# A change to a kernel

A Trainium2 kernel in raw Bass. Each change is traced through the code before it is run; then its result is given, and at the end why.

## The inputs

From the reference program:

~~~python
D_MODEL = 1024
BATCH = 1
SEQ = 256
DEPTH = 2
DEC_BATCH = 8
DEC_SEQ = 8
PAST_LEN = 2048
PAGE_SIZE = 128
D_MIX = 2 * D_MODEL
HG_WIDTH = D_MIX // 2
HG_KDIM = 128
HG_HEADS = HG_WIDTH // HG_KDIM
HG_VDIM = HG_WIDTH // HG_HEADS
HG_CHUNK = 32
LB_FLOOR = 1e-30
M_DINNER = D_MIX - HG_WIDTH
M_HEADDIM = 64
M_HEADS = M_DINNER // M_HEADDIM
M_DSTATE = 128
M_GROUPS = 2
CONV_W = 4
CONV_DIM = M_DINNER + 2 * M_GROUPS * M_DSTATE
M_CHUNK = 64
DT_MIN = 0.001
DT_MAX = 0.1
D_FF = 2816
EPS = 1e-6
PROJ_SIZES = (HG_HEADS * HG_KDIM, HG_HEADS * HG_KDIM, HG_HEADS * HG_VDIM, HG_HEADS * HG_VDIM, M_DINNER, CONV_DIM, M_HEADS)
D_PROJ = sum(PROJ_SIZES)
PROJ_SPLITS = tuple(int(s) for s in np.cumsum(PROJ_SIZES)[:-1])
kernel_name = "hymba_hgrn2_mamba2_macaron_step"
_drawn_inputs = setup_inputs
def setup_inputs(seed: int = 0) -> dict:
    key = jax.random.key(seed)
    ks = jax.random.split(key, 24)
    f32 = jnp.float32
    def nrm(k, shape, fan):
        return jax.random.normal(k, shape, f32) * (fan ** -0.5)
    def gauss(k, shape, s=1.0):
        return jax.random.normal(k, shape, f32) * s
    dt = jnp.exp(jax.random.uniform(ks[9], (DEPTH, M_HEADS), f32) * (math.log(DT_MAX) - math.log(DT_MIN)) + math.log(DT_MIN))
    return {
        "x_prompt": gauss(ks[0], (BATCH, SEQ, D_MODEL)),
        "x_sample": gauss(ks[1], (DEC_BATCH, DEC_SEQ, D_MODEL)),
        "state_hgrn": gauss(ks[2], (DEPTH, DEC_BATCH, HG_HEADS, HG_KDIM, HG_VDIM), 0.5),
        "state_ssm": gauss(ks[3], (DEPTH, DEC_BATCH, M_HEADS, M_HEADDIM, M_DSTATE), 0.5),
        "state_conv": gauss(ks[4], (DEPTH, DEC_BATCH, CONV_W - 1, CONV_DIM)),
        "w_in": nrm(ks[5], (DEPTH, D_MODEL, D_PROJ), D_MODEL),
        "hg_lb_logits": gauss(ks[6], (DEPTH, HG_HEADS * HG_KDIM)),
        "conv_w": nrm(ks[7], (DEPTH, CONV_W, CONV_DIM), CONV_W),
        "conv_b": gauss(ks[8], (DEPTH, CONV_DIM), 0.02),
        "dt_bias": dt + jnp.log(-jnp.expm1(-dt)),
        "a_log": jnp.log(jax.random.uniform(ks[10], (DEPTH, M_HEADS), f32, minval=1.0, maxval=16.0)),
        "d_skip": 1.0 + gauss(ks[11], (DEPTH, M_HEADS), 0.1),
        "hg_norm_w": 1.0 + gauss(ks[12], (DEPTH, HG_WIDTH), 0.05),
        "ssm_norm_w": 1.0 + gauss(ks[13], (DEPTH, M_DINNER), 0.05),
        "w_out": nrm(ks[14], (DEPTH, D_MIX, D_MODEL), D_MIX),
        "ffn1_w_gate": nrm(ks[15], (DEPTH, D_MODEL, D_FF), D_MODEL),
        "ffn1_w_up": nrm(ks[16], (DEPTH, D_MODEL, D_FF), D_MODEL),
        "ffn1_w_down": nrm(ks[17], (DEPTH, D_FF, D_MODEL), D_FF),
        "ffn2_w_gate": nrm(ks[18], (DEPTH, D_MODEL, D_FF), D_MODEL),
        "ffn2_w_up": nrm(ks[19], (DEPTH, D_MODEL, D_FF), D_MODEL),
        "ffn2_w_down": nrm(ks[20], (DEPTH, D_FF, D_MODEL), D_FF),
        "norm_gain": 1.0 + gauss(ks[21], (DEPTH, 6, D_MODEL), 0.05),
    }
def setup_inputs(seed=0):
    import zlib
    import numpy as np
    out = dict(_drawn_inputs(seed))
    spreads = {}
    factors = {}
    for name, (base, spread) in spreads.items():
        noise = np.random.default_rng([zlib.crc32(name.encode()), seed]).standard_normal(out[name].shape)
        drawn = base * np.exp(spread * noise) if base else spread * noise
        out[name] = __import__('jax').numpy.asarray(drawn.astype(out[name].dtype))
    for name, factor in factors.items():
        out[name] = (out[name] * factor).astype(out[name].dtype)
    return out
~~~

## The kernel

This version passes the check below. Parts that the changes do not touch are left out, as marked.

~~~python
from contextlib import ExitStack
import concourse.bass as bass
from concourse import mybir
F32 = mybir.dt.float32
F32R = mybir.dt.float32r
I32 = mybir.dt.int32
U8 = mybir.dt.uint8
ACT = mybir.ActivationFunctionType
ALU = mybir.AluOpType
ds = bass.ds
P = 128
LAYERS = 2
D = 1024
DT_ = D // P
SEQ = 256
NB, SL = 8, 8
NS = NB * SL
T = SEQ + NS
FF = 2816
FT = FF // P
KD = 128
HH_ = 8
HG = 4
MH, HD = 16, 64
PAIRS = MH // 2
CT = 12
CW = 4
PADP = CW - 1 + SEQ
PADS = CW - 1 + SL
# ... lines 30 to 53 left out
TILES = ((0, 128), (128, 128), (256, 64))
TURNS = (0, 2, 1)
# ... lines 56 to 61 left out
    def __init__(self, ctx, nc, name, per_layer, before=0):
        self.sem = ctx.enter_context(nc.semaphore(name))
        self.per_layer, self.before = per_layer, before
    def after(self, l, n):
        return l * self.per_layer + (n + self.before)
# ... lines 67 to 69 left out
def build(nc, a, o, ctx):
    base = (nc.sbuf_base + 31) // 32 * 32
    top = nc.sbuf_usable_end
    def place(name, shape, dtype, at):
        size = 4 if dtype in (F32, F32R, I32) else 1
        n = size
        for s in shape[1:]:
            n *= s
        assert at + n <= top, (name, at + n, top)
        return nc.alloc_sbuf_tensor_at(name, shape, dtype, offset=at), (at + n + 31) // 32 * 32
    at = base
    X, at = place("X", [P, DT_, T], F32, at)
    at_xh = at
    XH, at = place("XH", [P, DT_, T], F32R, at)
    at_xl = at
    XL, at = place("XL", [P, DT_, T], F32R, at)
    at_hh = at
    HH, at = place("HH", [P, FT, T], F32R, at)
    at_hl = at
    HL, at = place("HL", [P, FT, T], F32R, at)
    RAW, at = place("RAW", [P, 2, UNIT], F32, at)
    WH, at = place("WH", [P, 2, UNIT], F32R, at)
    WL, at = place("WL", [P, 2, UNIT], F32R, at)
    IDENT, at = place("IDENT", [P, P], F32, at)
    ONES, at = place("ONES", [P, P], F32, at)
    TRI, at = place("TRI", [P, P], F32, at)
    USTR, at = place("USTR", [P, P], F32, at)
    TRI8, at = place("TRI8", [NS, NS], F32, at)
    USTR8, at = place("USTR8", [NS, NS], F32, at)
    TRI8P, at = place("TRI8P", [NS, P], F32, at)
    MASK, at = place("MASK", [P, 8, P], U8, at)
    BLK4, at = place("BLK4", [NS, NB // 2], F32, at)
    SEL, at = place("SEL", [P, HG, P], F32, at)
    PALL, at = place("PALL", [P, LAYERS, C_END], F32, at)
    PAR, at = place("PAR", [P, C_END], F32, at)
    EPST, at = place("EPST", [P, 1], F32, at)
    FREE, at = place("FREE", [P, 1], F32, at)
    FREEV, at = place("FREEV", [P, 1], F32, at)
    at_cumt = at
    CUMT, at = place("CUMT", [32 + MH, T], F32, at)
    DTR, _ = place("DTR", [P, T], F32, at_cumt)
    RINV, at = place("RINV", [P, T], F32, at)
    WDT, at = place("WDT", [P, DT_, 32], F32, at)
    DSEL, at = place("DSEL", [P, MH], F32, at)
    DTT, at = place("DTT", [P, 3, MH], F32, at)
    DTW, at = place("DTW", [P, 5, 3, MH], F32, at)
    AT, at = place("AT", [P, 3, MH], F32, at)
    REM, at = place("REM", [P, 4, MH], F32, at)
    CUMS, at = place("CUMS", [P, 3, MH], F32, at)
# ... lines 119 to 130 left out
    IBK, e = place("IBK", [NS, NB], I32, e)
    FB, e = place("FB", [NS, 2, NB], F32, e)
# ... lines 133 to 147 left out
    VF1, _ = place("VF1", [P, HG, T], F32, at_hl + 12 * T * 4)
    GO1, _ = place("GO1", [P, HG, T], F32, at_hl + 4 * T * 4)
    SUF, e = place("SUF", [P, HG, T], F32, e)
    at_w = e
    W, e = place("W", [P, 2, HG, T], F32, e)
    SQO, _ = place("SQO", [P, HG, T], F32, at_w)
    FS, _ = place("FS", [P, HG, T], F32, at_w)
    RTO, _ = place("RTO", [P, T], F32, at_w + HG * T * 4)
    QM, _ = place("QM", [P, 2, HG, P], F32, e)
    VF0, e = place("VF0", [P, HG, T], F32, e)
# ... lines 158 to 164 stand in the diff
    VM, e = place("VM", [NS, NB // 2, KD], F32, e)
    YT, e = place("YT", [P, 2, KD], F32, e)
    tail = 16 * T * 4
    SIN0, e0 = place("SIN0", [P, NB, KD], F32, at_hh + tail)
    SIN1, e1 = place("SIN1", [P, NB, KD], F32, at_hl + tail)
    S1, e0 = place("S1", [P, HG, KD], F32, e0)
    S2, e1 = place("S2", [P, HG, KD], F32, e1)
    assert e0 <= at_hl and e1 <= at_hl + FT * T * 4
    at_xb = arena
    XB, e = place("XB", [P, CT, XBW], F32, arena)
# ... lines 175 to 182 left out
    XC, e = place("XC", [P, CT, T], F32, e)
    Z, _ = place("Z", [P, PAIRS, T], F32, at_hl + 8 * T * 4)
    at_dtx = e
    DTX, e = place("DTX", [P, 3, MH * HD], F32, e)
    BTOK, ebt = place("BTOK", [P, 3, 2 * P], F32, e)
# ... lines 188 to 192 left out
    SIN2, e6 = place("SIN2", [P, NB, KD], F32, at_acc)
    WXB, e6 = place("WXB", [P, MH * HD], F32, e6)
    assert e6 <= at_acc + 2 * 4 * XBW * 4
    SIN = (SIN0, SIN1, SIN2)
    HSIN2 = [place(f"HSIN2{g}", [P, NB, KD], F32, at_hh + (4, 12)[g] * T * 4)[0] for g in range(2)]
    HSIN = [(SIN0, SIN1, s) for s in HSIN2]
    CO, eco = place("CO", [27, CT * P], F32, at_hh + 8 * T * 4)
    CM, eco = place("CM", [P, 2, 2, P], F32, eco)
    BMK, eco = place("BMK", [NS, NB // 2, P], F32, eco)
    assert eco <= at_hh + tail
    WX, e3 = place("WX", [P, 3, MH * HD], F32, at_xb)
# ... lines 204 to 210 stand in the diff
    YX, e4 = place("YX", [P, 2, 2, HD], F32, at_xh)
    SP, e4 = place("SP", [P, 2, P], F32, e4)
    assert e4 <= at_xl
    HTS, e5 = place("HTS", [P, NB, P], F32, at_xl)
    assert e5 <= at_hh
    SQS, _ = place("SQS", [P, PAIRS, T], F32, at_xb)
    PS = ctx.enter_context(nc.psum_tensor("PS", [P, 8, 512], F32))
    def gain(l, i, k):
        return PALL[:, l, C_GAIN + 8 * i + k:C_GAIN + 8 * i + k + 1]
    def col(c):
        return PAR[:, c:c + 1]
    def sig(name, per_layer=0, before=0):
        return Signal(ctx, nc, name, per_layer, before)
# ... lines 224 to 249 left out
    x_ready = sig("x_ready", 24, 3)
    gr_ready = sig("gr_ready", FT)
    sg_ready = sig("sg_ready", FT)
    sr_ready = sig("sr_ready", FT)
    h_ready = sig("h_ready", FT, 2)
    hh_ready = sig("hh_ready", FT)
    hl_ready = sig("hl_ready", FT)
    fsig_ready = sig("fsig_ready", 2 + 4)
    fk_ready = sig("fk_ready", 2 * 8)
    q_ready = sig("q_ready", 1 + 2)
    q_first = sig("q_first", 1)
# ... lines 261 to 266 stand in the diff
    picked = sig("picked", 2 * 8)
    vturn_ready = sig("vturn_ready", 2 * 3)
    vtok_ready = sig("vtok_ready", 2 * 3)
    kturn_ready = sig("kturn_ready", 2 * 3)
    ktok_ready = sig("ktok_ready", 2 * 3)
    sp1_ready = sig("sp1_ready", 2)
    s1_ready = sig("s1_ready", 2)
    sp2_ready = sig("sp2_ready", 2)
    s2_ready = sig("s2_ready", 2)
    s2_stored = sig("s2_stored", 2 * 16, 16)
    hs_in = tuple(sig(f"hs_in{s}", 2 * 16 * n) for s, n in enumerate(SLOT_HEADS))
# ... lines 278 to 313 left out
    xb_ready = sig("xb_ready", 12)
    z_ready = sig("z_ready", 4)
    acc_ready = sig("acc_ready", CT)
    tap_ready = sig("tap_ready", 3 * CT)
    xc_ready = sig("xc_ready", 6)
    cs_ready = sig("cs_ready", 2)
    csturn_ready = sig("csturn_ready", 1)
    co_ready = sig("co_ready", 1)
    co_stored = sig("co_stored", 32)
    xturn_ready = sig("xturn_ready", 3)
# ... lines 324 to 329 stand in the diff
    ht1p_ready = sig("ht1p_ready", 1)
    ht1_ready = sig("ht1_ready", 1)
    span_ready = sig("span_ready", 2 * PAIRS)
    seg_ready = sig("seg_ready", PAIRS)
    e_ready = sig("e_ready", 4 * PAIRS)
    st_ready = sig("st_ready", 2 * PAIRS)
    ms_in = tuple(sig(f"ms_in{s}", 16 * n) for s, n in enumerate((3, 3, 2)))
    ms_stored = tuple(sig(f"ms_stored{s}", 16 * n, 16) for s, n in enumerate((3, 3, 2)))
    hts_turned = sig("hts_turned", PAIRS)
    hts_ready = sig("hts_ready", PAIRS)
    y_ready = sig("y_ready", PAIRS)
    cm_ready = sig("cm_ready", 3)
    ecx_ready = sig("ecx_ready", 1)
    yx_raw = sig("yx_raw", PAIRS)
    yx_ready = sig("yx_ready", 4 * PAIRS)
    ydone = sig("ydone", PAIRS)
    tri8p_step = sig("tri8p_step")
    supd_ready = sig("supd_ready", PAIRS)
    sdecayed = sig("sdecayed", PAIRS)
    spn_ready = sig("spn_ready", PAIRS)
    ssm_new = sig("ssm_new", PAIRS)
# ... lines 351 to 357 left out
    ysn_ready = sig("ysn_ready", PAIRS)
# ... lines 359 to 369 left out
    def _(sp):
        sp.dma_start(XROW[:, 0:2, :], a["x_prompt"][0].rearrange("(n p) d -> p n d", p=P)).then_inc(x_rows_in.sem, 16)
        sp.dma_start(XROW[0:NS, 2, :], a["x_sample"].rearrange("b t d -> (b t) d")).then_inc(x_rows_in.sem, 16)
# ... lines 373 to 395 left out
        def ssm_states_out(l, i):
            sp.wait_ge(spn_ready.sem, spn_ready.after(l, i + 1))
# ... lines 398 to 402 left out
        for l in range(LAYERS):
# ... lines 404 to 420 left out
            for i in range(PAIRS):
                ssm_states_out(l, i)
                if i + 3 < PAIRS:
# ... lines 424 to 430 left out
        for c in range(4):
# ... lines 432 to 434 left out
            sp.dma_start(o["y_sample"].rearrange("b t d -> (b t) d")[:, d], YROW[0:NS, 2, d]).then_inc(y_stored.sem, 16)
        sp.wait_ge(y_stored.sem, 128)
    @block.gpsimd
    def _(pool):
        nc.gpsimd.iota(IT[:], pattern=[[1, P]], base=0, channel_multiplier=0).then_inc(iota_done.sem, 1)
        nc.gpsimd.iota(IS[:], pattern=[[0, P]], base=0, channel_multiplier=1).then_inc(iota_done.sem, 1)
        nc.gpsimd.iota(IBK[:], pattern=[[-SL, NB]], base=0, channel_multiplier=1).then_inc(iota_done.sem, 1)
        nc.gpsimd.memset(WDT[:, :, MH:32], 0.0).then_inc(wdt_zero.sem, 1)
        pool.wait_ge(const_step.sem, 8)
        nc.gpsimd.tensor_tensor(DSEL[:], IDENT[:, 0:MH], IDENT[:, 32:32 + MH], ALU.add).then_inc(dsel_ready.sem, 1)
        for j in (2, 3):
            pool.wait_ge(dsel_ready.sem, j - 1)
            nc.gpsimd.tensor_tensor(DSEL[:], DSEL[:], IDENT[:, 32 * j:32 * j + MH], ALU.add).then_inc(dsel_ready.sem, 1)
        def blocked(src, n):
            return (src.rearrange("p (o v) -> p o v", o=1).broadcast_to([NS, NB // 2, n]),
                    BLK4[:].rearrange("p (b o) -> p b o", o=1).broadcast_to([NS, NB // 2, n]))
        def parted_queries(l, g):
# ... lines 452 to 454 left out
            for r in range(2):
                c = slice(SL * r, SL * r + SL)
                nc.gpsimd.tensor_copy(
                    QM[:, r].rearrange("p h (j c) -> p h j c", c=32)[:, :, :, c],
                    W[:, 0, :, SEQ:T].rearrange("p h (j c) -> p h j c", c=2 * SL)[:, :, :, c]).then_inc(qm_ready.sem, 1)
        def hgrn(l, g):
            if g == 0:
                pool.wait_ge(unit_done.sem, unit_done.after(l, U_IN + 1))
                pool.wait_ge(ohl_ready.sem, ohl_ready.after(l, 0))
            else:
                pool.wait_ge(w_ready.sem, w_ready.after(l, 16))
            one = ONES[:, 0:1].rearrange("p (a b) -> p a b", a=1).broadcast_to([P, HG, T])
# ... lines 467 to 472 stand in the diff
                    pool.wait_ge(upd_ready.sem, upd_ready.after(l, g * 4 + h))
                if g == 1 and h == 0:
                    pool.wait_ge(ohl_ready.sem, ohl_ready.after(l, 1))
                nc.gpsimd.tensor_tensor(VM[:], *blocked(VTOK[0:NS, 2, h * KD:(h + 1) * KD], KD),
                                        ALU.mult).then_inc(vm_ready.sem, 1)
                if h == 0:
                    parted_queries(l, g)
                if g == 1 and h == 0:
                    nc.gpsimd.memset(XB[:, :, 0:CW - 1], 0.0).then_inc(zeros_ready.sem, 1)
                pool.wait_ge(qs_ready.sem, qs_ready.after(l, g * 4 + h + 1))
                s = HSIN[g][h % 3]
                nc.gpsimd.tensor_tensor(
                    s[:], s[:],
                    PROJ[g][0][:, h, SEQ + SL - 1:T:SL].rearrange("p (b o) -> p b o", o=1).broadcast_to([P, NB, KD]),
                    ALU.mult).then_inc(decayed.sem, 1)
        def blocked_keys(g):
            nc.gpsimd.tensor_tensor(
                BMK[:], BTOK[0:NS, 2, g * P:(g + 1) * P].rearrange("p (o v) -> p o v", o=1).broadcast_to([NS, NB // 2, P]),
                BLK4[:].rearrange("p (b o) -> p b o", o=1).broadcast_to([NS, NB // 2, P]), ALU.mult).then_inc(bmk_ready.sem, 1)
        def mamba(l):
            pool.wait_ge(xb_ready.sem, xb_ready.after(l, 12))
            pool.wait_ge(upd_ready.sem, upd_ready.after(l, 8))
            nc.gpsimd.tensor_tensor(CS[:, :, 0:3], XB[:, :, SEQ:PADP],
                                    ONES[:, 0:1].rearrange("p (a b) -> p a b", a=1).broadcast_to([P, CT, 3]),
                                    ALU.mult).then_inc(cs_ready.sem, 1)
            nc.gpsimd.tensor_copy(
                CS[:, :, 3:27].rearrange("p c (b j) -> p c b j", j=3),
                XB[:, :, PADP:].rearrange("p c (b j) -> p c b j", j=PADS)[:, :, :, SL:]).then_inc(cs_ready.sem, 1)
            pool.wait_ge(hs_stored[2].sem, hs_stored[2].after(l, 32))
            nc.gpsimd.memset(CM[:], 0.0).then_inc(cm_ready.sem, 1)
            pool.wait_ge(cm_ready.sem, cm_ready.after(l, 1))
            pool.wait_ge(rem_ready.sem, rem_ready.after(l, 3))
            pool.wait_ge(xc_ready.sem, xc_ready.after(l, 6))
            for r in range(2):
                c = slice(SL * r, SL * r + SL)
# ... lines 508 to 513 stand in the diff
                nc.gpsimd.tensor_tensor(
                    WX[0:tn, n, :].rearrange("p (h d) -> p h d", d=HD),
                    DTX[0:tn, n, :].rearrange("p (h d) -> p h d", d=HD),
                    REM[0:tn, n, :].rearrange("p (h o) -> p h o", o=1).broadcast_to([tn, MH, HD]),
                    ALU.mult).then_inc(wx_ready.sem, 1)
                if j == 0:
                    nc.gpsimd.tensor_tensor(
                        WXB[:].rearrange("p (h d) -> p h d", d=HD), DTX[:, 0, :].rearrange("p (h d) -> p h d", d=HD),
                        REM[:, 3, :].rearrange("p (h o) -> p h o", o=1).broadcast_to([P, MH, HD]), ALU.mult).then_inc(wx_ready.sem, 1)
                if j == 1:
                    pool.wait_ge(btok_ready.sem, btok_ready.after(l, 2))
                    blocked_keys(0)
            for i in range(PAIRS):
# ... lines 527 to 529 left out
                nc.gpsimd.tensor_tensor(
                    s[:], s[:],
                    DEC[:, i % 2].rearrange("p (b o) -> p b o", o=1).broadcast_to([P, NB, P]),
# ... lines 533 to 536 left out
        def ffn(l, f):
            def pair(j, par):
                pool.wait_ge(sg_ready.sem, sg_ready.after(l, j) + 1)
                nc.gpsimd.tensor_tensor(SR[:, par], SG[:, par],
                                        RINV[:].rearrange("p (o t) -> p o t", o=1).broadcast_to([P, 2, T]),
# ... lines 542 to 553 left out
    def _(act):
# ... lines 555 to 579 left out
        for n in (0, 2):
            t0, tn = TILES[n]
            act.wait_ge(x_turned.sem, n + 1)
            copy(X[:, :, t0:t0 + tn],
                 PS[:, 2 * n:2 * n + 2, :].rearrange("p b (k t) -> p (b k) t", t=P)[:, :, 0:tn]).then_inc(x_ready.sem, 1)
        act.wait_ge(lb_step.sem, 3)
        nc.scalar.activation(LBW[:, 3:5], LBW[:, 3:5], ACT.Exp).then_inc(lb_exp.sem, 1)
        nc.scalar.activation(PALL[:, :, C_A:C_A + MH], PS[:, 7, PROWC_AT + 2 * MH:PROWC_AT + 4 * MH].rearrange("p (l h) -> p l h", h=MH),
                             ACT.Exp).then_inc(lb_exp.sem, 1)
# ... lines 589 to 591 left out
        def inverse_root(l, n, to, ps):
# ... lines 593 to 595 left out
            nc.scalar.activation(RINV[:], RINV[:], ACT.Exp, scale=-0.5).then_inc(rinv_ready.sem, 1)
# ... lines 597 to 680 left out
        def conv_input(l, j):
# ... lines 682 to 685 left out
            copy(XB[:, 2 * j:2 * j + 2, CW - 1:PADP], PS[:, 6:8, 0:SEQ]).then_inc(xb_ready.sem, 1)
            copy(XB[:, 2 * j:2 * j + 2, PADP:].rearrange("p c (b j) -> p c b j", j=PADS)[:, :, :, CW - 1:],
                 PS[:, 6:8, SEQ:T].rearrange("p c (b j) -> p c b j", j=SL)).then_inc(xb_ready.sem, 1)
            split_hi(l, ahead(u))
        def values(l, g):
            for j, n in enumerate(TURNS):
                tn = TILES[n][1]
                act.wait_ge(vturn_ready.sem, vturn_ready.after(l, g * 3 + j + 1))
                copy(VTOK[0:tn, n, :], PS[0:tn, 4 + j % 2, :]).then_inc(vtok_ready.sem, 1)
# ... lines 695 to 703 left out
        def conv_silu(l, q):
            act.wait_ge(tap_ready.sem, tap_ready.after(l, 12 * q + 12))
            nc.scalar.activation(XC[:, 4 * q:4 * q + 4, 0:SEQ], ACC[q][:, :, 0:SEQ], ACT.Silu).then_inc(xc_ready.sem, 1)
            nc.scalar.activation(
                XC[:, 4 * q:4 * q + 4, SEQ:].rearrange("p c (b j) -> p c b j", j=SL),
                ACC[q][:, :, PADP:].rearrange("p c (b j) -> p c b j", j=PADS)[:, :, :, 0:SL], ACT.Silu).then_inc(xc_ready.sem, 1)
# ... lines 710 to 715 left out
        def hgrn(l, g):
# ... lines 717 to 760 left out
            nc.scalar.activation(RTO[:], RTO[:], ACT.Exp, scale=-0.5).then_inc(orinv_ready.sem, 1)
# ... lines 762 to 773 left out
        def softplus(l):
            nc.scalar.preload_act_table_set("natural_log_exp_and_others")
            for f in range(2):
                for r, n in ROWS:
                    if f == 0:
                        act.wait_ge(dt_step.sem, dt_step.after(l, 4))
                        nc.scalar.activation(DTW[r, 2, n], DTW[r, 1, n], ACT.Exp).then_inc(dt_exp.sem, 1)
# ... lines 781 to 783 left out
        def mamba(l):
# ... lines 785 to 788 left out
            for k, (r, n) in enumerate(ROWS):
                nc.scalar.activation(REM[r, n], PS[r, 1, 0:48].rearrange("p (n h) -> p n h", h=MH)[:, n], ACT.Exp).then_inc(rem_ready.sem, 1)
            nc.scalar.activation(REM[:, 3], PS[:, 1, 48:64], ACT.Exp).then_inc(rem_ready.sem, 1)
            nc.scalar.activation(ECX[:], PS[:, 1, 80:144].rearrange("p (n c) -> p n c", c=32)[:, :, 0:MH], ACT.Exp).then_inc(ecx_ready.sem, 1)
# ... lines 793 to 797 left out
            gate(l, 2)
            act.wait_ge(xc_ready.sem, xc_ready.after(l, 4))
            conv_silu(l, 2)
            act.wait_ge(hs_stored[2].sem, hs_stored[2].after(l, 32))
            act.wait_ge(csturn_ready.sem, csturn_ready.after(l, 1))
            copy(CO[:].rearrange("p (b c) -> p b c", b=3), PS[0:27, 0:3, :]).then_inc(co_ready.sem, 1)
            act.wait_ge(co_ready.sem, co_ready.after(l, 1))
            act.dma_start(o["conv_prompt"][ds(l, 1), 0].rearrange("o j c -> (o j) c"), CO[0:3, :]).then_inc(co_stored.sem, 16)
            act.dma_start(o["conv_sample"][ds(l, 1)].rearrange("o b j c -> (o b j) c"), CO[3:27, :]).then_inc(co_stored.sem, 16)
            def decays(i):
                act.wait_ge(span_ready.sem, span_ready.after(l, 2 * i + 1))
# ... lines 809 to 815 stand in the diff
                for h in range(2):
                    r = slice(HD * h, HD * h + HD)
                    nc.scalar.activation(DEC[r, i % 2], PS[r, 4 + h, SEQ + SL - 1:T:SL], ACT.Exp).then_inc(e_ready.sem, 1)
            def tokens(j):
                n = TURNS[j]
                tn = TILES[n][1]
                act.wait_ge(xturn_ready.sem, xturn_ready.after(l, j + 1))
                copy(BTOK[0:tn, n, :], PS[0:tn, 5 if j == 1 else 2, 0:2 * P]).then_inc(btok_ready.sem, 1)
            decays(0)
            tokens(0)
            nc.scalar.preload_act_table_set("silu_and_others")
# ... lines 827 to 832 left out
            copy(HT1[:].rearrange("p (g c) -> p g c", g=2), PS[:, 4:6, :]).then_inc(ht1_ready.sem, 1)
            nc.scalar.preload_act_table_set("exp_and_others")
            act.wait_ge(ecx_ready.sem, ecx_ready.after(l, 1))
            for i in range(PAIRS):
# ... lines 837 to 841 left out
                if i:
                    act.wait_ge(y_ready.sem, y_ready.after(l, i))
                for s in range(2):
                    for h in range(2):
                        c = P * s + HD * h
                        copy(YX[:, s, h], PS[:, 1, c:c + HD], ECX[:, s, 2 * i + h:2 * i + h + 1]).then_inc(yx_ready.sem, 1)
                act.wait_ge(sp_stored[i % 2].sem, sp_stored[i % 2].after(l, i // 2 * 16))
                copy(SP[:, i % 2], PS[:, 1, 2 * P:3 * P]).then_inc(spn_ready.sem, 1)
                if i + 1 < PAIRS:
# ... lines 851 to 865 left out
            nc.scalar.activation(SQS[:, 0:2], SQS[:, 0:2], ACT.Exp, scale=-0.5).then_inc(srinv_ready.sem, 1)
# ... lines 867 to 894 left out
        for c in range(4):
# ... lines 896 to 898 left out
            copy(YROW[0:NS, 2, d], PS[0:NS, 2 * c + 1, 0:2 * P]).then_inc(yout_ready.sem, 1)
    @block.vector
    def _(dve):
        V = nc.vector
# ... lines 903 to 923 left out
        V.tensor_scalar(IDENT[:], FIT[:], 0.0, None, ALU.is_equal).then_inc(const_step.sem, 1)
# ... lines 925 to 927 left out
        V.scalar_tensor_tensor(TRI8[:], FIX[0:NS, 0:NS], 8.0, TRI[0:NS, 0:NS], ALU.is_lt, ALU.mult).then_inc(const_step.sem, 1)
        V.scalar_tensor_tensor(USTR8[:], FIX[0:NS, 0:NS], 8.0, USTR[0:NS, 0:NS], ALU.is_lt, ALU.mult).then_inc(const_step.sem, 1)
# ... lines 930 to 932 left out
        V.tensor_copy(TRI8P[:].rearrange("p (j c) -> p j c", c=32)[:, :, 0:2 * SL],
                      TRI8[:].rearrange("p (j c) -> p j c", c=2 * SL)).then_inc(tri8p_step.sem, 1)
# ... lines 935 to 937 left out
        V.tensor_copy(MASK[:, 0], IDENT[:]).then_inc(const_step.sem, 1)
        V.tensor_tensor(MASK[:, 1:8], FGE[:, 0:7], FGE[:, 1:8], ALU.subtract).then_inc(const_step.sem, 1)
        V.tensor_scalar(FB[:, 0], IBK[:], 0.0, None, ALU.is_ge).then_inc(const_step.sem, 1)
        V.tensor_scalar(FB[:, 1], IBK[:], float(SL), None, ALU.is_ge).then_inc(const_step.sem, 1)
# ... lines 942 to 947 left out
        t0, tn = TILES[1]
        dve.wait_ge(x_turned.sem, 2)
        V.tensor_copy(X[:, :, t0:t0 + tn],
# ... lines 951 to 958 left out
        for h in range(2):
            r = slice(HD * h, HD * h + HD)
            V.tensor_copy(PALL[r, :, C_DSK:C_DSK + PAIRS], pc[r, 2, :, h::2]).then_inc(params_done.sem, 1)
# ... lines 962 to 1038 left out
        def ffn(l, f, up, down):
            def pair(j, par, hl, gate, up_):
# ... lines 1041 to 1043 left out
                V.tensor_tensor(SG[:, par], PS[:, 4 * par:4 * par + 2, 0:T],
                                RINV[:].rearrange("p (o t) -> p o t", o=1).broadcast_to([P, 2, T]), ALU.mult).then_inc(gr_ready.sem, 1)
# ... lines 1046 to 1064 left out
        def halves(buf, m):
            if m <= 4:
                v = buf.rearrange("p h t -> p (h t)").rearrange("p (n two m) -> p n two m", two=2, m=m)
                return v[:, :, 0, :], v[:, :, 1, :]
            v = buf[:, :, 0:SEQ].rearrange("p h (n two m) -> p h n two m", two=2, m=m)
            return v[:, :, :, 0, :], v[:, :, :, 1, :]
        def last(half, m):
            return (half[:, :, m - 1:m] if len(half.shape) == 3 else half[:, :, :, m - 1:m]).broadcast_to(list(half.shape))
        def pick(l, g, i):
            b = 3 * (i % 2)
            for n in range(2):
# ... lines 1076 to 1082 stand in the diff
            pre, kf = PROJ[g][0:2]
            dve.wait_ge(fsig_ready.sem, fsig_ready.after(l, g * 4 + 2))
            for h in range(HG):
                w = [col(g * 4 + (b + h)) for b in (C_OML, C_LBF)]
                V.tensor_scalar(pre[:, h], pre[:, h], w[0], w[1], ALU.mult, ALU.add).then_inc(fk_ready.sem, 1)
                V.tensor_scalar(kf[:, h], kf[:, h], w[0], None, ALU.mult).then_inc(fk_ready.sem, 1)
        def older_tap(l, q, j):
            for c in range(4):
                k = 4 * q + c
                if j == 0:
                    dve.wait_ge(acc_ready.sem, acc_ready.after(l, k + 1))
# ... lines 1094 to 1097 left out
        def first_weighted(l, g):
            pre, kf, qf = PROJ[g][0:3]
            dve.wait_ge(hgz_ready.sem, hgz_ready.after(l, g * 3 + 3))
# ... lines 1101 to 1107 left out
        def hgrn(l, g):
# ... lines 1109 to 1142 left out
            for h in range(HG):
                q = V.scalar_tensor_tensor(S2[:, h], S1[:, h], PRE[:, h, SEQ - 1:SEQ], PS[:, 5, h * KD:(h + 1) * KD], ALU.mult, ALU.add)
# ... lines 1145 to 1176 left out
        def first_projected(l):
            dve.wait_ge(dtp_ready.sem, dtp_ready.after(l, 1))
            V.tensor_copy(DTR[:], PS[:, 7, 0:T]).then_inc(dtr_ready.sem, 1)
            for c in range(2):
                V.tensor_tensor(FS[:, 2 * c:2 * c + 2], PS[:, 2 * c:2 * c + 2, 0:T],
                                RINV[:].rearrange("p (o t) -> p o t", o=1).broadcast_to([P, 2, T]), ALU.mult).then_inc(fs_ready.sem, 1)
        def dt_first(l):
            dve.wait_ge(dturn_ready.sem, dturn_ready.after(l, 1))
            for r, n in ROWS:
                V.tensor_tensor(DTW[r, 0, n], PS[r, 0, T:T + 48].rearrange("p (n h) -> p n h", h=MH)[:, n],
                                PAR[r, C_DTB:C_DTB + MH].rearrange("p (o h) -> p o h", o=1).broadcast_to([r.stop, n.stop - n.start, MH]),
# ... lines 1188 to 1191 left out
        def dt_rest(l):
# ... lines 1193 to 1199 left out
            step(4, lambda r, n: V.reciprocal(DTW[r, 4, n], DTW[r, 4, n]))
            step(5, lambda r, n: V.tensor_tensor(DTW[r, 3, n], DTW[r, 3, n], DTW[r, 4, n], ALU.mult))
            step(6, lambda r, n: V.scalar_tensor_tensor(DTW[r, 3, n], DTW[r, 1, n], 0.0, DTW[r, 3, n], ALU.is_equal, ALU.add))
            step(7, lambda r, n: V.tensor_tensor(DTW[r, 3, n], DTW[r, 3, n], DTW[r, 2, n], ALU.mult))
            step(8, lambda r, n: V.scalar_tensor_tensor(DTT[r, n], DTW[r, 0, n], 0.0, DTW[r, 3, n], ALU.max, ALU.add))
            step(9, lambda r, n: V.tensor_tensor(
                AT[r, n], DTT[r, n],
                PAR[r, C_A:C_A + MH].rearrange("p (o h) -> p o h", o=1).broadcast_to([r.stop, n.stop - n.start, MH]), ALU.mult))
        def spans(l, i):
            dve.wait_ge(seg_ready.sem, seg_ready.after(l, i + 1))
# ... lines 1210 to 1219 stand in the diff
        def mamba(l):
            for q in (1, 2):
                for j in range(3):
                    older_tap(l, q, j)
                split_lo(l, ahead(unit(U_IN + 22 + q)))
            spans(l, 0)
            for j, n in enumerate(TURNS):
                tn = TILES[n][1]
                dve.wait_ge(xturn_ready.sem, xturn_ready.after(l, j + 1))
                b = 3 if j == 1 else 0
                V.tensor_tensor(DTX[0:tn, n, :].rearrange("p (h d) -> p h d", d=HD),
                                PS[0:tn, b:b + 2, :].rearrange("p b (h d) -> p (b h) d", d=HD),
                                DTT[0:tn, n, :].rearrange("p (h o) -> p h o", o=1).broadcast_to([tn, MH, HD]),
                                ALU.mult).then_inc(dtx_ready.sem, 1)
            for j, n in enumerate(TURNS):
                tn = TILES[n][1]
                dve.wait_ge(g_ready.sem, g_ready.after(l, 2 if j == 2 else 1))
                tri = TRI if n < 2 else TRI8
                b, c = ((6, 0), (6, 2 * P), (7, 0))[j]
                V.tensor_tensor(GM[0:tn, n, :, 0:tn], PS[0:tn, b, c:c + 2 * P].rearrange("p (g t) -> p g t", g=2)[:, :, 0:tn],
                                tri[:].rearrange("p (o t) -> p o t", o=1).broadcast_to([tn, 2, tn]), ALU.mult).then_inc(gm_ready.sem, 1)
            dve.wait_ge(gm_ready.sem, gm_ready.after(l, 3))
            def weigh(i):
                g = i // 4
                dve.wait_ge(e_ready.sem, e_ready.after(l, 4 * i + 1))
# ... lines 1245 to 1251 stand in the diff
                if i + 1 < PAIRS:
                    spans(l, i + 1)
                dve.wait_ge(sdecayed.sem, sdecayed.after(l, i + 1))
                dve.wait_ge(supd_ready.sem, supd_ready.after(l, i + 1))
                s = SIN[i % 3][:].rearrange("p (c b) n -> p c (b n)", c=2)
                V.tensor_tensor(s, s, PS[:, 2:4, :], ALU.add).then_inc(ssm_new.sem, 1)
                if i + 1 < PAIRS:
                    weigh(i + 1)
                if i == 3:
                    split_lo(l, ahead(unit(U_IN + 25)))
                dve.wait_ge(y_ready.sem, y_ready.after(l, i + 1))
                V.scalar_tensor_tensor(XC[:, i], XC[:, i], col(C_DSK + i), PS[:, 0, 0:T], ALU.mult, ALU.add).then_inc(ydone.sem, 1)
            dve.wait_ge(z_ready.sem, z_ready.after(l, 4))
            dve.wait_ge(ydone.sem, ydone.after(l, PAIRS))
            for g in range(2):
                V.tensor_tensor(Z[:, 4 * g:4 * g + 4], XC[:, 4 * g:4 * g + 4], Z[:, 4 * g:4 * g + 4], ALU.mult).then_inc(yz_ready.sem, 1)
# ... lines 1268 to 1278 left out
            for k in range(PAIRS):
# ... lines 1280 to 1286 left out
        for l in range(LAYERS):
# ... lines 1288 to 1297 left out
            for c in range(8):
                if c == 1:
                    first_projected(l)
                if c == 2:
                    u = unit(U_IN + 2)
                    dve.wait_ge(unit_done.sem, unit_done.after(l, u[1]) + 1)
                    V.scalar_tensor_tensor(QF0[:, 0:2], PS[:, 4:6, 0:T], QSCALE,
                                           RINV[:].rearrange("p (o t) -> p o t", o=1).broadcast_to([P, 2, T]), ALU.mult, ALU.mult
# ... lines 1306 to 1323 left out
    def _(pe):
        pe.wait_ge(consts_done.sem, 1)
        pe.wait_ge(x_rows_in.sem, 32)
        for n, (t0, tn) in enumerate(TILES):
            for k in range(DT_):
                c = (k % 4) * P
                q = pe.transpose(PS[:, 2 * n + k // 4, c:c + tn], XROW[0:tn, n, k * P:(k + 1) * P], IDENT[0:tn, 0:tn])
            q.then_inc(x_turned.sem, 1)
        pe.wait_ge(params_in.sem, 16 * 9)
        for l in range(LAYERS):
            pe.transpose(PS[:, 6, l * NROW_A:(l + 1) * NROW_A], PROWA[:, l, :], IDENT[0:NROW_A, 0:NROW_A])
            pe.transpose(PS[:, 7, l * 48:(l + 1) * 48], PROWB[:, l, :], IDENT[0:48, 0:48])
# ... lines 1336 to 1426 left out
        def scores(l, g, i):
            b = 3 * (i % 2)
            lhs, rhs = (PROJ[g][1][:], PROJ[g][2][:]) if i == 0 else (W[:, i % 2], W[:, i % 2])
            for n, (t0, tn) in enumerate(TILES if i < 4 else TILES[:2]):
                for h in range(HG):
                    q = pe.matmul(PS[0:tn, b + n, h * tn:(h + 1) * tn], lhs[:, h, t0:t0 + tn], rhs[:, h, t0:t0 + tn],
                                  start=True, stop=True)
            q.then_inc(score_ready.sem, 1)
        def turn(src, n, bank, sem):
            t0, tn = TILES[n]
            for h in range(HG):
                q = pe.transpose(PS[0:tn, bank, h * KD:(h + 1) * KD], src[:, h, t0:t0 + tn], IDENT[:])
            q.then_inc(sem.sem, 1)
        def first_heads(l):
            for c in range(8):
                if c == 3:
# ... lines 1443 to 1446 left out
                    for n, (t0, tn) in enumerate(TILES):
                        q = pe.matmul(PS[0:tn, 0, T + n * MH:T + (n + 1) * MH], DTR[:, t0:t0 + tn], DSEL[:], start=True, stop=True)
# ... lines 1449 to 1474 left out
        def hgrn(l, g):
# ... lines 1476 to 1510 left out
            if g == 1:
                for c in range(3):
                    q = pe.transpose(PS[:, 5, c * 96:(c + 1) * 96], CROW[:, c * P:(c + 1) * P], IDENT[0:96, 0:96])
# ... lines 1514 to 1520 left out
            for n, s in enumerate((sp1_ready, sp2_ready)):
                pe.wait_ge(ktok_ready.sem, ktok_ready.after(l, g * 3 + 2 * n + 1))
                if g == 1:
                    pe.wait_ge(pads_ready.sem, pads_ready.after(l, 3))
                for h in range(HG):
                    c = slice(h * KD, (h + 1) * KD)
                    q = pe.matmul(PS[:, 4 + n, c], KTOK[:, n, c], VTOK[:, n, c], start=True, stop=True)
                q.then_inc(s.sem, 1)
            pe.wait_ge(s1_ready.sem, s1_ready.after(l, g + 1))
            for h in range(HG):
                c = slice(h * KD, (h + 1) * KD)
                s = h % 3
                pe.wait_ge(hs_in[s].sem, hs_in[s].after(l, 16 * (g * SLOT_HEADS[s] + h // 3 + 1)))
# ... lines 1534 to 1540 stand in the diff
                    for j in range(4):
                        p = slice(32 * j, 32 * j + 32)
                        q = pe.matmul(PS[p, h, T:T + P], QM[:, r, h, p], HSIN[g][s][:, 2 * j + r], start=False, stop=(r == 1),
                                      skip_group_check=True)
                q.then_inc(qs_ready.sem, 1)
                pe.wait_ge(vm_ready.sem, vm_ready.after(l, g * 4 + h + 1))
                if h:
                    pe.wait_ge(snew_ready.sem, snew_ready.after(l, g * 4 + h))
                else:
                    pe.wait_ge(s2_ready.sem, s2_ready.after(l, g + 1))
                for b in range(2):
# ... lines 1552 to 1556 left out
                pe.matmul(PS[:, h, SEQ:T].rearrange("p (j c) -> p j c", c=2 * SL), YT[:, h % 2],
                          IDENT[:].rearrange("p (j c) -> p j c", c=32)[:, :, 0:2 * SL], start=False, stop=True,
                          skip_group_check=True).then_inc(o_ready.sem, 1)
# ... lines 1560 to 1573 left out
        def mamba(l):
# ... lines 1575 to 1578 left out
            for n, (t0, tn) in enumerate(TILES):
# ... lines 1580 to 1583 left out
            for n, (t0, tn) in enumerate(TILES):
                tri = TRI if n < 2 else TRI8
                pe.matmul(PS[0:tn, 1, (4 + n) * MH:(5 + n) * MH], tri[:], AT[0:tn, n, :], start=True, stop=True)
                for r in range(2):
                    q = pe.matmul(PS[32 * r:32 * r + MH, 0, t0:t0 + tn], AT[0:tn, n, :], tri[:], start=True, stop=True)
            q = pe.matmul(PS[:, 1, 7 * MH:8 * MH], TRI8P[:], AT[0:NS, 2, :], start=True, stop=True)
            q.then_inc(remp_ready.sem, 1)
            def running_sums(i):
# ... lines 1592 to 1594 left out
                for h in range(2):
                    r = slice(32 * h, 32 * h + MH)
                    c = 32 * h + 2 * i + h
                    q = pe.matmul(PS[:, 4 + h, 0:T], IDENT[r, c:c + 1].broadcast_to([MH, P]), CUMT[r, :], start=True, stop=True)
# ... lines 1599 to 1603 left out
            for c in range(CT):
                q = pe.transpose(PS[0:27, c // 4, (c % 4) * P:(c % 4 + 1) * P], CS[:, c, :], IDENT[:])
            q.then_inc(csturn_ready.sem, 1)
# ... lines 1607 to 1609 left out
            def turned(j):
                t0, tn = TILES[TURNS[j]]
                b, bb = (3, 5) if j == 1 else (0, 2)
                for k in range(10):
                    c = (k % 4) * P
                    q = pe.transpose(PS[0:tn, (b + k // 4) if k < 8 else bb, c:c + P], XC[:, k, t0:t0 + tn], IDENT[:])
# ... lines 1616 to 1628 left out
            for j, n in enumerate(TURNS):
                t0, tn = TILES[n]
                b, c = ((6, 0), (6, 2 * P), (7, 0))[j]
                for g in range(2):
                    q = pe.matmul(PS[0:tn, b, c + g * P:c + g * P + tn], XC[:, 8 + g, t0:t0 + tn], XC[:, 10 + g, t0:t0 + tn],
                                  start=True, stop=True)
                if j:
                    q.then_inc(g_ready.sem, 1)
            pe.wait_ge(wx_ready.sem, wx_ready.after(l, 1))
            pe.wait_ge(dtx_ready.sem, dtx_ready.after(l, 2))
            pe.wait_ge(btok_ready.sem, btok_ready.after(l, 2))
            for g in range(2):
                q = pe.matmul(PS[:, 4 + g, :], BTOK[:, 0, g * P:(g + 1) * P], WX[:, 0, g * 512:(g + 1) * 512], start=True, stop=True)
            q.then_inc(ht1p_ready.sem, 1)
# ... lines 1643 to 1648 stand in the diff
                pe.wait_ge(ms_in[i % 3].sem, ms_in[i % 3].after(l, (i // 3 + 1) * 16))
                if i:
                    pe.wait_ge(hts_ready.sem, hts_ready.after(l, i))
# ... lines 1652 to 1657 stand in the diff
                for b in range(2):
# ... lines 1659 to 1672 stand in the diff
                if i == 0:
                    pe.wait_ge(cm_ready.sem, cm_ready.after(l, 3))
                for r in range(2):
                    for j in range(4):
                        p = slice(32 * j, 32 * j + 32)
                        q = pe.matmul(PS[p, 1, P:2 * P], CM[:, g, r, p], HTS[:, 2 * j + r], start=(r == 0), stop=(r == 1))
                q.then_inc(yx_raw.sem, 1)
# ... lines 1680 to 1698 stand in the diff
            by_rows(l, unit(U_OUT), 0, first=True)
            by_rows(l, unit(U_OUT + 1), 2)
            by_rows(l, unit(U_OUT + 2), 4)
            pe.wait_ge(sqssum_ready.sem, sqssum_ready.after(l, 4))
            for g in range(2):
                for b, t, n in SPARE:
                    q = pe.matmul(PS[:, b + 4 * g, T:T + n], ONES[:], SQS[:, 4 * g, t:t + n], start=False, stop=True,
                                  skip_group_check=True)
            q.then_inc(sstat_ready.sem, 1)
            pe.wait_ge(sroot_ready.sem, sroot_ready.after(l, 2))
# ... lines 1709 to 1720 left out
        for c in range(4):
            pe.wait_ge(x_ready.sem, x_ready.after(LAYERS, 0) - 6 + 2 * c)
            for kk in range(2):
                for n, (t0, tn) in enumerate(TILES):
                    d = n * 2 * P + kk * P if n < 2 else kk * P
                    q = pe.transpose(PS[0:tn, 2 * c + n // 2, d:d + P], X[:, 2 * c + kk, t0:t0 + tn], IDENT[:])
# ... lines 1727 to 1730 left out
_OUTS = (("y_prompt", (1, SEQ, D)), ("y_sample", (NB, SL, D)),
         ("hgrn_prompt", (LAYERS, 1, HH_, KD, KD)), ("ssm_prompt", (LAYERS, 1, MH, HD, P)),
         ("conv_prompt", (LAYERS, 1, CW - 1, CT * P)), ("hgrn_sample", (LAYERS, NB, HH_, KD, KD)),
         ("ssm_sample", (LAYERS, NB, MH, HD, P)), ("conv_sample", (LAYERS, NB, CW - 1, CT * P)))
# ... lines 1735 to 1745 left out
~~~

## The check

Each version is built for the chip and then run in the instruction-level simulator with its race detector on. The run must end, and the outputs must be finite and agree with the reference within bounds. A version can fail by a data race, a semaphore race, a deadlock, NaN or inf, wrong values, a read of memory that it has not written, or a refusal by the build. The simulator fills memory that was never written with NaN and refuses most reads of bytes that still belong to an earlier tile. The race detector takes semaphore waits and drains, with what follows from them, as order. Queue order serves between TensorE's matmuls and transposes, except in the row-tile case below; on another engine it does not order a compute instruction's write after an earlier compute instruction's read, whatever the distance. It also counts as data races, when nothing orders them, two engines on one PSUM bank and 32-partition quadrant, reads included; two matmuls from different row tiles of one tiling mode into one bank and quadrant; and two Pool instructions in which different Q7 cores both read or both write the same 16 partitions, the cores being counted from each operand's start partition. A wait on an engine's compute instruction covers its earlier compute instructions. Most reads of SBUF or PSUM bytes last written under another tensor's name are refused, padding included.

## Change 1, to the kernel above

~~~diff
--- before.py
+++ after.py
@@ -158,7 +158,7 @@
     PROJ = ((PRE0, KF0, QF0, VF0, GO0), (PRE1, KF1, QF1, VF1, GO1))
     at_apr = e
     APR, e = place("APR", [P, 2, HG, P], F32, e)
-    ASM, e = place("ASM", [NS, HG, NS], F32, e)
+    ASM, e = place("ASM", [P, HG, NS], F32, e)
     VTOK, e = place("VTOK", [P, 3, HG * KD], F32, e)
     at_ktok = e
     KTOK, e = place("KTOK", [P, 3, HG * KD], F32, e)
@@ -204,7 +204,7 @@
     HT1, e3 = place("HT1", [P, MH * HD], F32, e3)
     assert e3 <= at_xb + CT * XBW * 4
     ST, _ = place("ST", [P, 2, 2, 2, P], F32, ebt)
-    STS, e7 = place("STS", [NS, 2, 2, NS], F32, e6)
+    STS, e7 = place("STS", [P, 2, 2, NS], F32, e6)
     DEC, e7 = place("DEC", [P, 2, NB], F32, e7)
     ECX, e7 = place("ECX", [P, 2, MH], F32, e7)
     assert e7 <= at_acc + 2 * 4 * XBW * 4
@@ -261,6 +261,7 @@
     v_ready = sig("v_ready", 2 * 2)
     go_ready = sig("go_ready", 2 * 2)
     hgz_ready = sig("hgz_ready", 2 * 3)
+    vpad_ready = sig("vpad_ready", 1)
     w_ready = sig("w_ready", 2 * 16)
     tree_ready = sig("tree_ready", 2 * 14)
     score_ready = sig("score_ready", 2 * 8)
@@ -324,6 +325,8 @@
     dtx_ready = sig("dtx_ready", 3)
     btok_ready = sig("btok_ready", 3)
     g_ready = sig("g_ready", 2)
+    mpad_ready = sig("mpad_ready", 2)
+    st_used = sig("st_used", PAIRS)
     gm_ready = sig("gm_ready", 3)
     wx_ready = sig("wx_ready", 4)
     bmk_ready = sig("bmk_ready", 2)
@@ -467,6 +470,10 @@
             nc.gpsimd.tensor_tensor(SUF[:], one, one, ALU.mult).then_inc(hgz_ready.sem, 1)
             nc.gpsimd.memset(APR[:], 0.0).then_inc(hgz_ready.sem, 1)
             nc.gpsimd.memset(ASM[:], 0.0).then_inc(hgz_ready.sem, 1)
+            if g == 0:
+                pool.wait_ge(hgz_ready.sem, hgz_ready.after(l, 3))
+                nc.gpsimd.memset(VTOK[NS:P, 2, :], 0.0).then_inc(vpad_ready.sem, 1)
+                pool.wait_ge(vpad_ready.sem, vpad_ready.after(l, 1))
             for h in range(HG):
                 pool.wait_ge(vtok_ready.sem, vtok_ready.after(l, g * 3 + 2))
                 if h:
@@ -508,6 +515,12 @@
                 nc.gpsimd.tensor_copy(
                     CM[:, :, r].rearrange("p g (j c) -> p g j c", c=32)[:, :, :, c],
                     XC[:, 10:12, SEQ:T].rearrange("p g (j c) -> p g j c", c=2 * SL)[:, :, :, c]).then_inc(cm_ready.sem, 1)
+            pool.wait_ge(csturn_ready.sem, csturn_ready.after(l, 1))
+            pool.wait_ge(cm_ready.sem, cm_ready.after(l, 3))
+            nc.gpsimd.memset(DTX[NS:P, 2, :], 0.0).then_inc(mpad_ready.sem, 1)
+            pool.wait_ge(mpad_ready.sem, mpad_ready.after(l, 1))
+            nc.gpsimd.memset(STS[NS:P], 0.0).then_inc(mpad_ready.sem, 1)
+            pool.wait_ge(mpad_ready.sem, mpad_ready.after(l, 2))
             for j, n in enumerate(TURNS):
                 tn = TILES[n][1]
                 pool.wait_ge(dtx_ready.sem, dtx_ready.after(l, j + 1))
@@ -809,7 +822,7 @@
                 nc.scalar.activation(ST[:, i % 2].rearrange("p n h t -> p (n h t)"), ST[:, i % 2].rearrange("p n h t -> p (n h t)"), ACT.Exp
                                      ).then_inc(e_ready.sem, 1)
                 act.wait_ge(span_ready.sem, span_ready.after(l, 2 * i + 2))
-                nc.scalar.activation(STS[:, i % 2].rearrange("p h t -> p (h t)"), STS[:, i % 2].rearrange("p h t -> p (h t)"), ACT.Exp
+                nc.scalar.activation(STS[0:NS, i % 2].rearrange("p h t -> p (h t)"), STS[0:NS, i % 2].rearrange("p h t -> p (h t)"), ACT.Exp
                                      ).then_inc(e_ready.sem, 1)
                 if i > 1:
                     act.wait_ge(sdecayed.sem, sdecayed.after(l, i - 1))
@@ -1076,7 +1089,7 @@
                 q = V.copy_predicated(APR[:, n], MASK[:, i:i + 1, :].broadcast_to([P, HG, P]),
                                       PS[:, b + n, :].rearrange("p (h t) -> p h t", t=P))
             if i < 4:
-                q = V.copy_predicated(ASM[:], MASK[0:NS, i:i + 1, 0:NS].broadcast_to([NS, HG, NS]),
+                q = V.copy_predicated(ASM[0:NS], MASK[0:NS, i:i + 1, 0:NS].broadcast_to([NS, HG, NS]),
                                       PS[0:NS, b + 2, 0:HG * NS].rearrange("p (h t) -> p h t", t=NS))
             q.then_inc(picked.sem, 1)
         def decays(l, g):
@@ -1210,10 +1223,10 @@
             if i == 0:
                 dve.wait_ge(cum_ready.sem, cum_ready.after(l, 4))
             if i > 1:
-                dve.wait_ge(y_ready.sem, y_ready.after(l, i - 1))
+                dve.wait_ge(st_used.sem, st_used.after(l, i - 1))
             for n, (t0, tn) in enumerate(TILES):
                 for h in range(2):
-                    q = V.tensor_scalar(ST[:, i % 2, n, h] if n < 2 else STS[:, i % 2, h], PS[0:tn, 4 + h, t0:t0 + tn],
+                    q = V.tensor_scalar(ST[:, i % 2, n, h] if n < 2 else STS[0:NS, i % 2, h], PS[0:tn, 4 + h, t0:t0 + tn],
                                         CUMS[0:tn, n, 2 * i + h:2 * i + h + 1], 0.0, ALU.subtract, ALU.min)
                 if n:
                     q.then_inc(span_ready.sem, 1)
@@ -1245,7 +1258,7 @@
                 s = ST[:, i % 2]
                 V.tensor_tensor(s, s, GM[:, 0:2, g:g + 1, :].broadcast_to([P, 2, 2, P]), ALU.mult).then_inc(st_ready.sem, 1)
                 dve.wait_ge(e_ready.sem, e_ready.after(l, 4 * i + 2))
-                s = STS[:, i % 2]
+                s = STS[0:NS, i % 2]
                 V.tensor_tensor(s, s, GM[0:NS, 2, g:g + 1, 0:NS].broadcast_to([NS, 2, NS]), ALU.mult).then_inc(st_ready.sem, 1)
             weigh(0)
             for i in range(PAIRS):
@@ -1534,7 +1547,9 @@
                 pe.matmul(PS[:, h, 0:P], VTOK[:, 0, c], APR[:, 0, h], start=True, stop=True)
                 pe.matmul(PS[:, h, P:SEQ], VTOK[:, 1, c], APR[:, 1, h], start=False, stop=False, skip_group_check=True)
                 pe.matmul(PS[:, h, P:SEQ], S1[:, h], W[:, 0, h, P:SEQ], start=False, stop=True, skip_group_check=True)
-                pe.matmul(PS[:, h, SEQ:T], VTOK[0:NS, 2, c], ASM[:, h], start=False, stop=False, skip_group_check=True)
+                if g == 0 and h == 0:
+                    pe.wait_ge(vpad_ready.sem, vpad_ready.after(l, 1))
+                pe.matmul(PS[:, h, SEQ:T], VTOK[:, 2, c], ASM[:, h], start=False, stop=False, skip_group_check=True)
                 if h == 0:
                     pe.wait_ge(qm_ready.sem, qm_ready.after(l, 3 * g + 3))
                 for r in range(2):
@@ -1643,6 +1658,13 @@
             pe.wait_ge(gm_ready.sem, gm_ready.after(l, 3))
             pe.wait_ge(btok_ready.sem, btok_ready.after(l, 3))
             pe.wait_ge(dtx_ready.sem, dtx_ready.after(l, 3))
+            def weighted_back(i):
+                pe.wait_ge(yx_ready.sem, yx_ready.after(l, 4 * i + 4))
+                pe.matmul(PS[:, 0, P:SEQ], YX[:, 0].rearrange("p h d -> p (h d)"), IDENT[:], start=False, stop=True,
+                          skip_group_check=True)
+                pe.matmul(PS[:, 0, SEQ:T].rearrange("p (j c) -> p j c", c=2 * SL), YX[:, 1].rearrange("p h d -> p (h d)"),
+                          IDENT[:].rearrange("p (j c) -> p j c", c=32)[:, :, 0:2 * SL], start=False, stop=True,
+                          skip_group_check=True).then_inc(y_ready.sem, 1)
             for i in range(PAIRS):
                 g = i // 4
                 cc = slice(i * P, (i + 1) * P)
@@ -1652,6 +1674,15 @@
                 for b in range(NB):
                     q = pe.transpose(PS[:, 6 + b // 4, (b % 4) * P:(b % 4 + 1) * P], SIN[i % 3][:, b], IDENT[:])
                 q.then_inc(hts_turned.sem, 1)
+                if i:
+                    weighted_back(i - 1)
+                    pe.wait_ge(spn_ready.sem, spn_ready.after(l, i))
+                else:
+                    pe.wait_ge(ht1_ready.sem, ht1_ready.after(l, 1))
+                    pe.wait_ge(wx_ready.sem, wx_ready.after(l, 4))
+                pe.matmul(PS[:, 1, 2 * P:3 * P], WXB[:, cc], BTOK[:, 0, g * P:(g + 1) * P], start=True, stop=False)
+                pe.matmul(PS[:, 1, 2 * P:3 * P], WX[:, 1, cc], BTOK[:, 1, g * P:(g + 1) * P], start=False, stop=True)
+                pe.matmul(PS[:, 1, 0:P], XC[:, 10 + g, P:SEQ], HT1[:, cc], start=True, stop=True)
                 pe.wait_ge(bmk_ready.sem, bmk_ready.after(l, g + 1))
                 if i:
                     pe.wait_ge(ssm_new.sem, ssm_new.after(l, i))
@@ -1659,14 +1690,6 @@
                     r = slice(32 * b, 32 * b + 32)
                     q = pe.matmul(PS[:, 2 + b, :], WX[r, 2, cc], BMK[r].rearrange("p b n -> p (b n)"), start=True, stop=True)
                 q.then_inc(supd_ready.sem, 1)
-                if i:
-                    pe.wait_ge(spn_ready.sem, spn_ready.after(l, i))
-                else:
-                    pe.wait_ge(ht1_ready.sem, ht1_ready.after(l, 1))
-                    pe.wait_ge(wx_ready.sem, wx_ready.after(l, 4))
-                pe.matmul(PS[:, 1, 2 * P:3 * P], WXB[:, cc], BTOK[:, 0, g * P:(g + 1) * P], start=True, stop=False)
-                pe.matmul(PS[:, 1, 2 * P:3 * P], WX[:, 1, cc], BTOK[:, 1, g * P:(g + 1) * P], start=False, stop=True)
-                pe.matmul(PS[:, 1, 0:P], XC[:, 10 + g, P:SEQ], HT1[:, cc], start=True, stop=True)
                 if i + 1 < PAIRS:
                     running_sums(i + 1)
                 pe.wait_ge(hts_ready.sem, hts_ready.after(l, i + 1))
@@ -1680,19 +1703,16 @@
                 pe.wait_ge(st_ready.sem, st_ready.after(l, 2 * i + 2))
                 if i:
                     pe.wait_ge(ydone.sem, ydone.after(l, i))
+                else:
+                    pe.wait_ge(mpad_ready.sem, mpad_ready.after(l, 2))
                 for n, (t0, tn) in enumerate(TILES):
-                    for h in range(2):
-                        c = (2 * i + h) * HD
-                        pe.matmul(PS[HD * h:HD * h + HD, 0, t0:t0 + tn], DTX[0:tn, n, c:c + HD],
-                                  ST[:, i % 2, n, h] if n < 2 else STS[:, i % 2, h], start=(n == 0), stop=(n == 0),
-                                  skip_group_check=True)
-                pe.wait_ge(yx_ready.sem, yx_ready.after(l, 4 * i + 2))
-                pe.matmul(PS[:, 0, P:SEQ], YX[:, 0].rearrange("p h d -> p (h d)"), IDENT[:], start=False, stop=True,
-                          skip_group_check=True)
-                pe.wait_ge(yx_ready.sem, yx_ready.after(l, 4 * i + 4))
-                pe.matmul(PS[:, 0, SEQ:T].rearrange("p (j c) -> p j c", c=2 * SL), YX[:, 1].rearrange("p h d -> p (h d)"),
-                          IDENT[:].rearrange("p (j c) -> p j c", c=32)[:, :, 0:2 * SL], start=False, stop=True,
-                          skip_group_check=True).then_inc(y_ready.sem, 1)
+                    for j in range(4):
+                        c = 2 * i * HD + 32 * j
+                        q = pe.matmul(PS[32 * j:32 * j + 32, 0, t0:t0 + tn], DTX[:, n, c:c + 32],
+                                      ST[:, i % 2, n, j // 2] if n < 2 else STS[:, i % 2, j // 2], start=(n == 0), stop=(n == 0),
+                                      skip_group_check=True)
+                q.then_inc(st_used.sem, 1)
+            weighted_back(PAIRS - 1)
             pe.wait_ge(ohl_ready.sem, ohl_ready.after(l, 2))
             pe.wait_ge(ydone.sem, ydone.after(l, PAIRS))
             pe.wait_ge(spn_ready.sem, spn_ready.after(l, PAIRS))
~~~

### Trace

1. Hunks in diff order.
- ASM goes from NS to P partitions, and so does STS.
- New semaphores: `vpad_ready` (1 per layer), `mpad_ready` (2), `st_used` (8).
- Pool zeroes `VTOK[NS:P, 2]` for g == 0.
- Pool mamba zeroes `DTX[NS:P, 2]` and `STS[NS:P]`, with waits.
- ACT exp, the DVE pick, spans and `weigh` narrow to `[0:NS]`; spans waits on `st_used` instead of `y_ready`.
- PE hgrn uses K=128 for the sample columns, with a `vpad_ready` wait.
- PE mamba gains `weighted_back`; its call for pair i-1 and the bank 1 state matmuls move before the supd matmuls. The intra-chunk matmuls become four 32-row outputs with K=128 in bank 0.

2. Space. `place` multiplies only `shape[1:]`, so ASM (4*64*4 = 1024 B) and STS (2*2*64*4 = 1024 B) keep their bytes per partition. No address moves.

3. Who writes ASM rows 64..127 before PE reads them? `memset(ASM[:], 0.0)` now covers all 128 rows, under the ASM name, in both groups. At g = 1, could that memset overtake PE's g = 0 reads? Pool's h = 3 trip waited `qs_ready` 4, which PE increments after the ASM matmul of h = 3. That wait closes it.

4. VTOK rows 64..127 of n = 2. ACT copies only `VTOK[0:tn, n]`, so the pad comes from Pool. PE waits `vpad_ready` at g = 0, h = 0, and later matmuls on that queue inherit the order. For g = 1 the pad must survive; rows 0..63 of the same bytes are live in g = 1 too, and ACT writes none of the upper rows. Tensors placed over them are partly unseen, but a write over 128 partitions there while rows 0..63 are live would also hit the live rows. The pads multiply zero ASM rows, giving exact zeros.

5. Pool core rule. A memset starting at partition 64 counts its cores from there, so cores 0..3 write partitions 64..127, which cores 4..7 write for a full operand. Before VTOK's memset stands `hgz_ready.after(l, 3)`, the third of three increments at g = 0 (SUF, APR, ASM), and a wait covers earlier ones. After it stands `vpad_ready` 1. In mamba, `cm_ready` 3 comes before (one memset and two copies), `mpad_ready` 1 between, and 2 after. Every neighbour is separated. The operands are SBUF, legal for Pool.

6. Does `DTX[NS:P, 2]` destroy live arena data? Pool has passed `upd_ready` 8, `hs_stored[2]`, `rem_ready` 3, `xc_ready` 6 and now `csturn_ready` 1. The hgrn matmuls on VTOK, APR and ASM precede the last update. CS, if it lies there, has been transposed by `csturn_ready`. STS lies in the part reserved from `at_acc`, over SUF and W; `xc_ready` 6 follows ACT's wait for `ohl_ready` 2 and its last ACC reads. The exact offset of CS is left out. PE meets both pads after `mpad_ready` 2, at i = 0. Each layer rewrites them.

7. Could the `csturn_ready` wait close a cycle? PE's CS transposes need `cs_ready`, which Pool issued earlier. The ACT `CO` copy follows the transposes and needs nothing from WX. Lines 1599 to 1603 are partly left out; nothing printed leads back to Pool.

8. Intra-chunk matmuls. c = 128i + 32j, head j // 2: j = 0, 1 give head 2i, j = 2, 3 head 2i+1, landing on partitions 0..63 and 64..127, as before. Columns are t0..t0+tn: 0..127, 128..255, 256..319. For n = 0, start=True on each quadrant clears that quadrant's bits in bank 0; n = 1, 2 find clear bits and overwrite. The Trainium skill's PSUM page puts clearing at bank x quadrant, so the four groups do not disturb each other. All have K = 128, hence one row tile. The output start 32j is a legal column tile.

9. Does anything clear bank 0 between these and `weighted_back(i)`? PE next transposes into banks 6, 7; running sums use 4, 5, states 1, updates 2, 3. `weighted_back` then adds to columns 128..255 and 256..319, whose bits are set. The removed `yx_ready` 4i+2 wait is subsumed by 4i+4.

10. ST slot reuse: spans(i) for i > 1 waits `st_used` i-1, meaning pair i-2's matmuls are done, the last reader of slot i % 2. At i = 2 that is count 1, pair 0; at i = 7, count 6, pair 5. Correct. ACT exp and `weigh` follow spans through `span_ready` and `e_ready`.

11. Deadlock by hand.
- i = 0: PE transposes, waits ht1 and wx 4, states, supd 1, running sums 1, `hts_ready` 1, `yx_raw` 1, st 2, intra, `st_used` 1.
- i = 1: PE needs `hts_ready` 1 and `ms_in`, transposes, waits `yx_ready` 4. ACT in trip 0 needs `yx_raw` 1 and no `y_ready`. `y_ready` 1 then follows; ACT's `spn_ready` 1 needs no PE step beyond `yx_raw`.
- PE supd 2 needs `ssm_new` 1, which DVE issues before its `y_ready` 1 wait. `st_ready` 4 comes from weigh(1), also before that wait; it needs ACT's decays(1), after spans(1). `ydone` 1 needs `y_ready` 1, already issued at this trip's start.
- Middle trip i = 4: ACT trip 3 waits `y_ready` 3, issued at PE trip 3's head, before `yx_raw` 4. spans(4) waits `st_used` 3, from PE trip 2. ms slot 1 needs pair 1's store, after `ssm_new` 2. No cycle.
- Last: `weighted_back(7)` after the loop gives `y_ready` 8, then `ydone` 8 is awaited.

12. Bank conflicts. Bank 1: states of pair i wait `spn_ready` i, ACT's last bank 1 read for pair i-1; for i = 0, `ht1_ready` follows REM and ECX on ACT. Bank 0: pair i's first write waits `ydone` i, DVE's read. `weighted_back` runs before DVE's read through `y_ready`. YX is rewritten only after `y_ready` i. Banks 6, 7: `hts_ready` i still guards them. Banks 2, 3: `ssm_new` i stays.

13. Weighing. No fault emerged. The riskiest new access is Pool's upper-half memset of DTX and STS over reused arena bytes; `xc_ready` 6 with `csturn_ready` 1 closes it in front, `mpad_ready` 2 behind. The reordered PE loop has every wait met by earlier work. The forecast is a pass, with residual doubt over the omitted placements.

Verdict before the run: it passes the check (chance of passing: 81 in 100).

### Result

The version passed the check.

## Why change 1 passed

A near version failed with a data race:

~~~text
RaceCondition: Serialization hazard (Pool instruction with Q7 core 4 writing SBUF partitions 64-79 then Pool instruction with Q7 core 0 writing SBUF partitions 64-79): the earlier instruction is Pool instruction #26 and engine Pool is only synchronized with Pool instructions through #23 when the current instruction issues; two Q7 cores both reading, or both writing, the same 16 SBUF partitions at the same time can corrupt data and hang the Pool engine (seen on trn2 hardware). Make the Pool engine wait for the earlier instruction's completion before it issues the current one.
Earlier instruction:
[cut]
~~~

From that version to this one:

~~~diff
--- before.py
+++ after.py
@@ -472,5 +472,7 @@
             nc.gpsimd.memset(ASM[:], 0.0).then_inc(hgz_ready.sem, 1)
             if g == 0:
+                pool.wait_ge(hgz_ready.sem, hgz_ready.after(l, 3))
                 nc.gpsimd.memset(VTOK[NS:P, 2, :], 0.0).then_inc(vpad_ready.sem, 1)
+                pool.wait_ge(vpad_ready.sem, vpad_ready.after(l, 1))
             for h in range(HG):
                 pool.wait_ge(vtok_ready.sem, vtok_ready.after(l, g * 3 + 2))
@@ -515,6 +517,9 @@
                     XC[:, 10:12, SEQ:T].rearrange("p g (j c) -> p g j c", c=2 * SL)[:, :, :, c]).then_inc(cm_ready.sem, 1)
             pool.wait_ge(csturn_ready.sem, csturn_ready.after(l, 1))
+            pool.wait_ge(cm_ready.sem, cm_ready.after(l, 3))
             nc.gpsimd.memset(DTX[NS:P, 2, :], 0.0).then_inc(mpad_ready.sem, 1)
+            pool.wait_ge(mpad_ready.sem, mpad_ready.after(l, 1))
             nc.gpsimd.memset(STS[NS:P], 0.0).then_inc(mpad_ready.sem, 1)
+            pool.wait_ge(mpad_ready.sem, mpad_ready.after(l, 2))
             for j, n in enumerate(TURNS):
                 tn = TILES[n][1]
~~~

The easiest break was among the new Pool memsets that start at partition 64. The message states the rule: two Q7 cores must not both write the same 16 partitions unless Pool waits for the earlier instruction. Cores are counted from the operand's start, so `memset(VTOK[NS:P, 2, :], 0.0)` puts core 0 on partitions 64-79, which core 4 writes in the full-height `memset(ASM[:], 0.0)` just before it.

The near version lacked the waits, and its message names exactly that shape: core 4 writing 64-79, then core 0 writing 64-79, with Pool synchronized only through an earlier instruction. The likely pair is the ASM and VTOK memsets, or SUF or APR in place of ASM; the message is cut before the operands.

In this version `pool.wait_ge(hgz_ready.sem, hgz_ready.after(l, 3))` stands before the VTOK memset and `vpad_ready` 1 behind it. In `mamba`, `cm_ready` 3 stands before the DTX memset, `mpad_ready` 1 between it and the STS memset, and `mpad_ready` 2 before the full-height WX work. Each added wait covers the earlier Pool instructions.

The rest holds too: the pad rows are written before PE reads them (`vpad_ready` 1, `mpad_ready` 2), and `st_used` i-1 guards the ST and STS slots.

On a chip. No chip run of this version is shown, and a pass in the simulator leaves that open.

The trace in hindsight. The forecast was right. Step 5 decided it: it counted cores 0..3 on partitions 64..127 against cores 4..7 of a full operand and closed each boundary with its wait, which is what the near version's message shows to be needed. Its count of three `hgz_ready` increments at g == 0 matches the SUF, APR and ASM lines, and step 10's counts, 1 at i = 2 and 6 at i = 7, recount correctly. Steps 4, 6 and 7 rested partly on left-out placements and PE lines; the pass settles, for the simulator, that the memsets spoil no live data and that the `csturn_ready` wait closes no cycle. Step 13 ranked the arena overlap as riskiest; the near version's fault was the core overlap of step 5.

To carry over. When a change adds a Pool memset on an upper partition slice beside full-height Pool work, count the Q7 cores from each operand's start and check for a completion wait on both sides of it.
